# A change to a kernel

A Trainium2 kernel in Tile. Each change is traced through the code before it is run; then its result is given, and at the end why.

## The inputs

From the reference program:

~~~python
D_MODEL = 1024
BATCH = 1
SEQ = 512
DEPTH = 1
HG_HEADS = 4
HG_HEAD_K = 128
HG_HEAD_V = 128
HG_KEY = HG_HEADS * HG_HEAD_K
HG_VAL = HG_HEADS * HG_HEAD_V
GLA_HEADS = 4
GLA_HEAD_K = 64
GLA_HEAD_V = 128
GLA_KEY = GLA_HEADS * GLA_HEAD_K
GLA_VAL = GLA_HEADS * GLA_HEAD_V
GLA_GATE_RANK = 16
GLA_GATE_NORMALIZER = 16.0
MIX_WIDTH = HG_VAL + GLA_VAL
IN_SPLITS = (HG_KEY, HG_KEY, HG_VAL, HG_VAL, GLA_KEY, GLA_KEY, GLA_VAL, GLA_GATE_RANK, GLA_VAL)
IN_WIDTH = sum(IN_SPLITS)
CHUNK = 64
PEER_HEADS = 8
PEER_N_KEYS = 128
PEER_N_EXPERTS = PEER_N_KEYS * PEER_N_KEYS
PEER_QUERY_DIM = 256
PEER_HALF = PEER_QUERY_DIM // 2
PEER_TOPK = 16
PEER_BLOCK = 128
EPS = 1e-6
D_MIX = D_MODEL
HEAD_DIM = 64
RET_WIDTH = D_MIX // 2
SB_WIDTH = D_MIX - RET_WIDTH
N_RET_HEADS = RET_WIDTH // HEAD_DIM
N_SB_HEADS = SB_WIDTH // HEAD_DIM
RET_CHUNK = 128
SB_BLOCK = 128
ROPE_BASE = 10000.0
IN_COLS = 4 * RET_WIDTH + 3 * SB_WIDTH
N_KEYS = 128
N_EXPERTS = N_KEYS * N_KEYS
def setup_inputs(seed=0):
    out = dict(first_inputs(seed))
    for name, value in second_inputs(seed + 1).items():
        if name != "x":
            out[name + "_2"] = value
    return out
def setup_inputs(seed=0):
    import zlib
    import numpy as np
    out = dict(_drawn_inputs(seed))
    spreads = {}
    factors = {'hg_lower_logits': 3.486,
     'hg_norm_g': 2.736,
     'sb_q_gain_2': 2.977,
     'sb_k_gain_2': 3.081,
     'gla_norm_g': 3.164,
     'norm2_g': 2.691}
    for name, (base, spread) in spreads.items():
        noise = np.random.default_rng([zlib.crc32(name.encode()), seed]).standard_normal(out[name].shape)
        drawn = base * np.exp(spread * noise) if base else spread * noise
        out[name] = __import__('jax').numpy.asarray(drawn.astype(out[name].dtype))
    for name, factor in factors.items():
        out[name] = (out[name] * factor).astype(out[name].dtype)
    return out
~~~

## The kernel

This version passes the check below. Parts that the changes do not touch are left out, as marked.

~~~python
from contextlib import ExitStack
from itertools import zip_longest
import numpy as np
import concourse.bacc as bacc
import concourse.bass as bass
import concourse.tile as tile
from concourse import mybir
from concourse.bass_utils import run_bass_kernel_spmd
F32 = mybir.dt.float32
F32R = mybir.dt.float32r
BF16 = mybir.dt.bfloat16
I32 = mybir.dt.int32
# ... lines 13 to 18 left out
T = 512
NT = 4
D = 1024
NK = 8
EPS = 1e-6
NE = 128
SPANS = (64, 32, 16, 8, 4, 2, 1)
STAIR = ((0, 1, 16), (1, 1, 8), (2, 1, 5), (3, 1, 4), (4, 1, 3), (5, 3, 2), (8, 8, 1))
NCAND = sum(n * m for _, n, m in STAIR)
GRP = 2
NEARLY = 28
NHELD = 0
# ... lines 31 to 36 stand in the diff
YS = 2
YH = 1
LP0 = 4
OB = 5
SLAB = 32
RAW = 4
XB = 8
MP1 = 1
MP2 = 2
# ... lines 46 to 54 left out
SHP = 3
RP_ACT = (0, 512, 1024)
PICK_MM = (45, 30, 30) + 8 * (27,) + (54,)
QUAD_MM = 13
LAST_MM = 8
PK = 2
LAG = 3
DOT = 2
POOL_L = 1
POOL_EQ = 9
GEND = 6
VD = 2
TD = T - 128
class K:
    def __init__(self, ctx, tc, a):
        self.tc, self.nc, self.a = tc, tc.nc, a
        nc = self.nc
        self.const = ctx.enter_context(tc.tile_pool(name="const", bufs=1))
        self.strm = ctx.enter_context(tc.tile_pool(name="strm", bufs=2))
        self.ps = ctx.enter_context(tc.tile_pool(name="ps", bufs=2, space=PSUM))
        self.dram = ctx.enter_context(tc.tile_pool(name="dram", bufs=1, space=DRAM))
# ... lines 76 to 83 left out
        self.XH = c.tile([128, NK, T], F32R, name="XH")
        self.XL = c.tile([128, NK, T], F32R, name="XL")
    def mm_tile(self, name, shape=(128, 512), tag="mm"):
        return self.ps.tile(list(shape), F32, name=name, tag=tag, bufs=4 if tag == "mm" else 2)
    def mm3(self, out, lH, lL, rH, rL, start, stop):
        mm = self.nc.tensor.matmul
        mm(out, lH, rH, start=start, stop=False)
        mm(out, lH, rL, start=False, stop=False)
        mm(out, lL, rH, start=False, stop=stop)
    def split(self, H, L, src, engine=None):
        self.nc.scalar.activation(H, src, AF.Copy)
        return (engine or self.nc.vector).tensor_tensor(L, src, H.bitcast(F32), op=ALU.subtract)
    def ln_exp(self):
        self.nc.scalar.preload_act_table_set("natural_log_exp_and_others")
    def rstd(self, pool, y, n, name, eps=EPS):
        nc, g = self.nc, y.shape[1]
# ... lines 100 to 105 left out
        else:
            e = eps if len(eps.shape) == 2 else r.rearrange("p (c h) -> p c h", c=eps.shape[1])
            nc.vector.scalar_tensor_tensor(e, e, 1.0 / n, eps, op0=ALU.mult, op1=ALU.add)
        nc.gpsimd.tensor_tensor(r, r, self.mhalf.to_broadcast([128, g]), op=ALU.pow)
# ... lines 110 to 116 left out
        self.nc.scalar.activation(junk, src, AF.Square, scale=1.0 / 32, accum_out=out)
    def turn(self, xn, t):
        nc, c = self.nc, slice(t * 128, (t + 1) * 128)
        for half in range(2):
# ... lines 121 to 125 left out
            H, L = (x[:, 4 * half:4 * half + 4, c] for x in (self.XH, self.XL))
            nc.scalar.activation(H, p, AF.Copy)
            nc.vector.tensor_tensor(L, p, H.bitcast(F32), op=ALU.subtract)
    def half_mean(self, pool, t, half):
        rs = pool.tile([128, 1], F32, name=f"rh{t}", tag="rrh", bufs=NT)
        j = pool.tile([128, D], F32, name="rsj", tag="rsj", bufs=1)
        self.square_mean(rs, j[:, :512], half)
        return rs
    def rms_rows(self, pool, t, row, gain, out=None, shift=None, known=None):
        nc = self.nc
        rs = pool.tile([128, 1], F32, name=f"rs{t}", tag="rrs", bufs=NT)
        j = pool.tile([128, D], F32, name="rsj", tag="rsj", bufs=1)
        o = 512 if known is not None else 0
        self.square_mean(rs, j[:, o:], row[:, o:])
        yield
        if known is None:
            nc.vector.tensor_scalar(rs, rs, EPS, None, op0=ALU.add)
        else:
            nc.vector.scalar_tensor_tensor(rs, rs, EPS, known, op0=ALU.add, op1=ALU.add)
        nc.gpsimd.tensor_tensor(rs, rs, self.mhalf, op=ALU.pow)
        if out is None:
            out = pool.tile([128, D], F32, name=f"xn{t}", tag="xn", bufs=NT)
        yield
        for c in HALVES:
            c = slice(*c)
            nc.vector.scalar_tensor_tensor(out[:, c], row[:, c], rs, gain[:, c], op0=ALU.mult, op1=ALU.mult)
            if shift is not None:
                (nc.gpsimd if t < SHP else nc.vector).tensor_tensor(out[:, c], out[:, c], shift[:, c], op=ALU.add)
        yield
        self.turn(out, t)
class Steps:
    def __init__(self, gens=()):
        self.waiting, self.live, self.ready = list(gens), [], 0
    def add(self, gen):
        self.waiting.append(gen)
    def step(self):
        if self.waiting:
            self.live.append(self.waiting.pop(0))
        going = [g for g in self.live[::-1] if next(g, g) is not g][::-1]
        self.ready += len(self.live) - len(going)
        self.live = going
    def until(self, n=NT):
        while self.ready < n:
            self.step()
# ... lines 170 to 176 stand in the diff
        n = self.at
        if n < len(self.srcs):
            self.raw[n] = self.K_.strm.tile([128, 1024], F32, name="sr", tag="raw", bufs=RAW)
            self.K_.nc.sync.dma_start(self.raw[n], self.srcs[n])
            self.at += 1
    def ready(self, n):
        K_, nc = self.K_, self.K_.nc
        while self.cut <= min(n, len(self.srcs) - 1):
# ... lines 185 to 190 stand in the diff
            (nc.gpsimd if self.on_pool(self.cut) else nc.vector).tensor_tensor(L, raw, H.bitcast(F32), op=ALU.subtract)
            self.part[self.cut] = H, L
# ... lines 193 to 199 stand in the diff
        self.items, self.at, self.gen = [], 0, None
    def add(self, gen, gate=lambda: True):
        self.items.append((gen, gate))
    def step(self):
        while self.at < len(self.items) and self.items[self.at][1]():
            if next(self.items[self.at][0], self) is not self:
                return True
            self.at += 1
        return False
    def run(self, count):
        for _ in range(count):
            if not self.step():
                return
    def need(self, item):
        while self.at <= item and self.step():
            pass
    def wait(self, item):
        self.need(item)
        while self.at <= item:
            yield
            self.need(item)
def weave(chains, filler, per, lag):
    live = []
    while chains or live:
        if chains and (not live or len(live) == 1 and live[0][1] >= lag):
            live.append([chains.pop(0), 0])
        for c in list(live):
            if next(c[0], c) is c:
# ... lines 228 to 230 left out
def columns(K_, ws, n, done):
    H, L = ws.take(n)
    p = K_.mm_tile("pc", tag="u")
    for k in range(NK):
        s = slice(k * 128, (k + 1) * 128)
        for i, (w, x) in enumerate(((H, K_.XH), (H, K_.XL), (L, K_.XH))):
            K_.nc.tensor.matmul(p, w[:, s], x[:, k, :], start=k == 0 and i == 0, stop=k == NK - 1 and i == 2)
            yield
    done(p)
def token_rows(K_, ws, n, XH, XL, tags, done, between=iter(()), steps=None, tail=False, order=range(NK)):
    outs = [K_.mm_tile(f"tr{t}", tag=tags[t]) for t in range(NT)]
    def part(u, t, w):
        for j in range(2):
            n, k = 2 * u + j, order[2 * u + j]
            s, c = slice(t * 128, (t + 1) * 128), slice(j * 512, (j + 1) * 512)
            K_.mm3(outs[t], XH[:, k, s], XL[:, k, s], w[0][:, c], w[1][:, c], n == 0, n == NK - 1)
        if u == 3:
            done(t, outs[t])
    for pair, together in ((0, steps is not None), (2, tail)):
        if together:
            w = [ws.take(n + pair), ws.take(n + pair + 1, False)]
            for t in range(NT):
                if steps:
                    steps.until(t + 1)
                for i in range(2):
                    part(pair + i, t, w[i])
            next(between, None)
        else:
            for u in (pair, pair + 1):
                w = ws.take(n + u)
                for t in range(NT):
                    part(u, t, w)
                next(between, None)
class Product:
    def __init__(self, K_, ws, n, XH, XL, order=range(NK)):
        self.K_, self.ws, self.n, self.XH, self.XL, self.order = K_, ws, n, XH, XL, order
# ... lines 267 to 278 left out
def gated_linear(K_, pool, q, k, lg, heads, vt, masks, ones, done, qz=None, through=None):
# ... lines 280 to 292 left out
        by = lambda x: x.rearrange("p (b t) -> p b t", t=2 * s)
# ... lines 294 to 309 left out
        for i, (r0, rn, _) in enumerate(heads):
            nc.scalar.activation(qz[r0:r0 + rn, i], q[r0:r0 + rn], AF.Copy)
    for _ in range(SY):
# ... lines 313 to 318 left out
    for _ in range(SZ):
# ... lines 320 to 327 left out
    S = []
    PT = [pool.tile([128, NT, 128], F32, name=f"PT{i}", tag=f"PT{i}", bufs=2) for i in range(nh)]
    for li, s in enumerate(levels):
# ... lines 331 to 342 left out
        for i, (r0, rn, _) in enumerate(heads):
            if s:
                p4 = p[:, i * 256:(i + 1) * 256].rearrange("p (c t) -> p c t", c=NT)
            else:
                p = K_.mm_tile("psc")
                for c in range(NT):
                    cs = slice(c * 128, (c + 1) * 128)
# ... lines 350 to 353 left out
            elif s == 64:
                nc.scalar.activation(PT[i][0:64, :, 64:128], p4[0:64], AF.Copy)
            elif s == 32:
# ... lines 357 to 359 left out
            else:
                odd = lambda x: x.rearrange("p c (b t) -> p c b t", t=2 * s)[:, :, :, s:]
                m = odd(masks[:, li:li + 1, :].to_broadcast([128, NT, 128]))
# ... lines 363 to 372 left out
        if li in (3, 4, 5):
# ... lines 374 to 376 left out
            S.append(pool.tile([128, vn], F32, name=f"S{c}", tag=f"S{c}", bufs=2))
# ... lines 378 to 385 left out
    for i, (r0, rn, vb) in enumerate(heads):
        po = K_.mm_tile("po", tag="acc")
        for c in range(NT):
            cs = slice(c * 128, (c + 1) * 128)
            nc.tensor.matmul(po[:, cs], PT[i][:, c], vt[c][:, vb * 128:(vb + 1) * 128], start=True, stop=c == 0)
            if c:
                nc.tensor.matmul(po[:, cs], qe[r0:r0 + rn, cs], S[c - 1][r0:r0 + rn, i * 128:(i + 1) * 128],
                                 start=False, stop=True)
        tails.append(done(i, po))
        next(tails[-1])
# ... lines 396 to 405 stand in the diff
    lgt = load("lgt", [128, 2, 4], a["hg_lower_logits"])
# ... lines 407 to 418 stand in the diff
    le = pool.tile([128, 2, 4], F32, name="le")
    nc.vector.tensor_tensor(le, lgt, lm[:, None, :].to_broadcast([128, 2, 4]), op=ALU.subtract)
    nc.scalar.activation(le, le, AF.Exp)
    ls = pool.tile([128, 4], F32, name="ls")
    nc.vector.tensor_tensor(ls, le[:, 0], le[:, 1], op=ALU.add)
    lb = pool.tile([128, 4], F32, name="lb")
# ... lines 425 to 429 left out
    hn = pool.tile([128, 2], F32, name="hn")
    nc.vector.tensor_scalar(hn, hng, 0.5, None, op0=ALU.mult)
    vg = [pool.tile([128, 512], F32, name=f"vg{t}") for t in range(NT)]
    tl = lambda name, bufs=2: pool.tile([128, T], F32, name=name, tag=name, bufs=bufs)
# ... lines 434 to 438 left out
    def low_rank():
        p = K_.mm_tile("plow", tag="u")
        for k in range(NK):
            K_.mm3(p[:16, :], wlh[:, k * 16:(k + 1) * 16], wll[:, k * 16:(k + 1) * 16],
                   K_.XH[:, k, :], K_.XL[:, k, :], k == 0, k == NK - 1)
        nc.scalar.activation(low, p[:16, :], AF.Copy)
    key2 = [pool.tile([128, 2, T], F32, name=f"key{i}", tag=f"key{i}") for i in range(2)]
    keys = [key2[hd // 2][:, hd % 2] for hd in range(4)]
    logs = [pool.tile([128, T], F32, name=f"log{hd}") for hd in range(6)]
    def forget(hd):
        def f(p):
            nc.scalar.activation(keys[hd], p, AF.Tanh, scale=0.5)
            nc.vector.tensor_scalar(keys[hd], keys[hd], om[:, hd:hd + 1], lb[:, hd:hd + 1], op0=ALU.mult, op1=ALU.add)
        return f
    with K_.tc.manual_schedule():
        token_rows(K_, ws, 4, K_.XH, K_.XL, ["acc", "acc", "mm", "mm"], v_done(vg))
        low_rank()
        ab = []
        for pr in range(2):
            pz = K_.mm_tile("pz")
            nc.tensor.matmul(pz, wgu[:, pr * 128:(pr + 1) * 128], low, start=True, stop=True)
            ab.append(tl("o"))
# ... lines 461 to 474 left out
    raw, gate = {}, {}
    def keep(key, scale=1.0):
# ... lines 477 to 534 left out
def by_halves(K_, ws, steps):
    w, out = [], [K_.mm_tile("qy") for _ in range(2)]
    for half in range(2):
# ... lines 538 to 541 left out
        for (H, L), p in zip(w, out):
            for k in range(NK):
                s = slice(k * 128, (k + 1) * 128)
                K_.mm3(p[:, c], H[:, s], L[:, s], K_.XH[:, k, c], K_.XL[:, k, c], k == 0, k == NK - 1)
            if half:
                ws.ready(ws.cut)
    return out
def top_k(K_, pool, ws, first, subk, TV, TI, side):
    nc = K_.nc
    def scores(hp, qT):
# ... lines 552 to 555 left out
        S = [sc[:, t * 128:(t + 1) * 128] for t in range(NT)]
        V, X = ([y[t][:, hp // 2, hp % 2, :] for t in range(NT)] for y in (TV, TI))
        rest = [pool.tile([128, 128], F32, name="rest", tag="rest", bufs=NT) for _ in range(NT)]
        for lo in (0, 8):
# ... lines 560 to 563 left out
            if lo == 0:
                for t in range(NT):
                    nc.vector.match_replace(rest[t], V[t][:, 0:8], S[t], -3.0e38)
                S = rest
    last = None
    for hp in range(16):
        if hp < len(first):
            p = first[hp]
        else:
            H, L = ws.take(hp)
            p = K_.mm_tile("qy")
            for k in range(NK):
                s = slice(k * 128, (k + 1) * 128)
                K_.mm3(p, H[:, s], L[:, s], K_.XH[:, k, :], K_.XL[:, k, :], k == 0, k == NK - 1)
        qT = pool.tile([128, T], F32, name="qT", tag="qT", bufs=2)
        nc.scalar.activation(qT, p, AF.Copy)
        if last:
            scores(hp - 1, last)
        if side:
            side(hp - 16, pool)
        last = qT
    yield
    scores(15, last)
# ... lines 587 to 593 stand in the diff
    for src, dst in ((TV, cand), (TF, code)):
        o = 0
        for a0, n, m in STAIR:
            nc.vector.tensor_tensor(
                dst[:, :, o:o + n * m].rearrange("p h (n m) -> p h n m", m=m),
                src[:, :, 0, a0:a0 + n][:, :, :, None].to_broadcast([128, 8, n, m]),
                src[:, :, 1, 0:m][:, :, None, :].to_broadcast([128, 8, n, m]), op=ALU.add)
# ... lines 601 to 603 left out
    for h0 in (0, 4):
        heads = range(h0, h0 + 4)
        rest = [t([128, NCAND], f"rest{h % 4}") for h in heads]
# ... lines 607 to 619 left out
    nc.vector.tensor_copy(posf, pos.rearrange("p h k -> p (h k)"))
    g = t([128, 128], "g") if keep is None else keep[1]
    g3 = g.rearrange("p (h k) -> p h k", h=8)
    nc.vector.tensor_tensor(g3, best, best[:, :, 0:1].to_broadcast([128, 8, 16]), op=ALU.subtract)
    waiting = []
    def reduced():
        q, eq = waiting.pop(0)
# ... lines 627 to 633 stand in the diff
        if waiting:
            reduced()
        waiting.append((q, eq))
        if q == 3:
            nc.scalar.activation(g, g, AF.Exp)
        if q % QY == QY - 1:
            yield
    reduced()
    sm = t([128, 8], "sm")
    nc.vector.tensor_reduce(sm, g3, axis=AX.X, op=ALU.add)
    nc.vector.reciprocal(sm, sm)
    nc.vector.tensor_tensor(g3, g3, sm[:, :, None].to_broadcast([128, 8, 16]), op=ALU.mult)
    if keep is not None:
        nc.vector.tensor_copy(keep[0], posf)
        return
    sel = t([128, 2, 128], "sel")
    i1, i2 = sel[:, 0], sel[:, 1]
# ... lines 651 to 660 left out
    out.append(idx)
class Gathered:
    def __init__(self, K_, pool, rows, hn, U, V):
        self.K_, self.rows, self.hn, self.U, self.V = K_, rows, hn, U, V
        t = lambda n, c, dt=F32: pool.tile([128, c], dt, name=n)
        self.ids, self.g, self.a = t("gid", 128, I32), t("gg", 128), t("ga", 128)
        self.n, self.queue = 0, []
    def fetch(self, upto):
        while self.n < min(256, upto):
            v, s = divmod(self.n, 128)
            r = self.rows.tile([128, D], F32, name="gr", tag="gr", bufs=5)
            self.K_.nc.gpsimd.indirect_dma_start(out=r, out_offset=None, in_=self.V if v else self.U,
                                                 in_offset=bass.IndirectOffsetOnAxis(ap=self.ids[:, s:s + 1], axis=0))
            self.queue.append((v, s, r))
            self.n += 1
    def use(self, upto):
        nc = self.K_.nc
        while self.queue and self.n - len(self.queue) < upto:
            v, s, r = self.queue.pop(0)
            w = self.a[:, s:s + 1]
            if not v:
                nc.vector.scalar_tensor_tensor(r, r, 1.0, self.hn, op0=ALU.mult, op1=ALU.mult, accum_out=w)
# ... lines 683 to 696 left out
        self.K_, self.ws, self.first, self.order, self.tile, self.done = K_, ws, first, order, tile, done
        self.mm = 0
    def run(self, count):
        K_, nc = self.K_, self.K_.nc
        for _ in range(count):
# ... lines 702 to 719 left out
def when():
    n = NE // GRP
    early = [p + FRONT for p in spread(NEARLY, n - FRONT)]
    return early, [p for p in range(n) if p not in early]
def in_order():
    return [g * GRP + j for part in when() for g in part for j in range(GRP)]
class Ahead:
    def __init__(self, K_, wq, sub, U, bufs):
        pool = lambda name: K_.tc.tile_pool(name=name, bufs=1, reuse_waits="tile", side="right")
        self.best, self.query = ExitStack(), ExitStack()
        tv = self.best.enter_context(pool("tv"))
        self.TV = [tv.tile([128, 8, 2, 16], F32, name=f"TV{t}") for t in range(NT)]
        self.TI = [tv.tile([128, 8, 2, 16], U32, name=f"TI{t}") for t in range(NT)]
        self.qp = self.query.enter_context(pool("qy"))
        self.subk = self.qp.tile([128, 16, 128], F32, name="subk")
        self.ws = Stream(K_, [wq[hp] for hp in range(16)] + [U[e] for e in in_order()],
                         lambda i: i >= LP0 and i < 16 + GRP * NEARLY and i % POOL_L == 0, self.qp, 2, bufs)
        K_.nc.sync.dma_start(self.subk, sub)
        self.ws.ready(1)
def peer(K_, ctx, hn, ah, first, V, UN, VN, side, end):
    nc, tc = K_.nc, K_.tc
    slabs = TD // SLAB
    gd = K_.dram.tile([slabs, 128, NE, SLAB], F32, name="gd", tag="gd", bufs=2)
    ad = K_.dram.tile([NE, 128, TD], F32, name="ad", tag="ad", bufs=2)
    inner = ExitStack()
    gp = ctx.enter_context(tc.tile_pool(name="gt", bufs=1, reuse_waits="tile"))
    pool = inner.enter_context(tc.tile_pool(name="pe", bufs=1, reuse_waits="tile"))
    n = NE // GRP
    early, late = when()
    held = [early[i] for i in spread(NHELD, NEARLY)]
    A = {}
    def a_tile(e):
        if e // GRP in held:
            return pool.tile([128, TD], F32, name=f"A{e}", tag=f"A{e}", bufs=1)
        return pool.tile([128, TD], F32, name="A", tag="A", bufs=GRP * (FRONT + 2))
    def done(e, t):
        p = e // GRP
        if p in early and p not in held:
            nc.sync.dma_start(ad[e], t)
        else:
            A[e] = t
    inw = Inward(K_, ah.ws, 16, in_order(), a_tile, done)
    gat = Gathered(K_, gp, pool, hn, UN, VN)
    TV, TI = ah.TV, ah.TI
    with ah.best as c1:
        with ah.query:
# ... lines 766 to 771 stand in the diff
        for i, _ in enumerate(zip_longest(*picks[:2])):
            inw.run(PICK_MM[min(i, len(PICK_MM) - 1)])
        gat.fetch(2)
        for t in range(1, NT):
            idx, waiting, fresh_ = found[t - 1], [], []
            ahead = picks[t + 1] if t + 1 < NT else iter(())
            for q in range(32 + LAG):
                if q < 32:
                    o1 = tk.tile([128, 4, 128], F32, name="o1", tag="o1", bufs=OB)
                    o2 = tk.tile([128, 4, 128], F32, name="o2", tag="o2", bufs=OB)
                    x = slice(4 * q, 4 * q + 4)
                    for o, i in ((o1, 0), (o2, 1)):
                        nc.vector.tensor_tensor(o, K_.iota[:, None, :].to_broadcast([128, 4, 128]),
                                                idx[:, i, x][:, :, None].to_broadcast([128, 4, 128]), op=ALU.is_equal)
                    fresh_.append((o1, x))
                while len(fresh_) > MLAG or q >= 32 and fresh_:
                    o, y = fresh_.pop(0)
                    nc.gpsimd.tensor_tensor(o, o, idx[:, 2, y][:, :, None].to_broadcast([128, 4, 128]), op=ALU.mult)
                if q < 32:
                    waiting.append((o1, o2))
                    if q % DOT == DOT - 1:
                        gat.use(gat.n - 2)
                        gat.fetch(gat.n + 1)
                    if q % PK == 0:
                        next(ahead, None)
                    inw.run(QUAD_MM if t + 1 < NT else LAST_MM)
                if q < LAG:
                    continue
                r = q - LAG
                o1, o2 = waiting.pop(0)
                p = K_.mm_tile("pg")
                for i in range(4):
                    nc.tensor.matmul(p[:, i * 128:(i + 1) * 128], o2[:, i], o1[:, i], start=True, stop=True)
                y = 4 * r % SLAB
                if y == 0:
                    st = tk.tile([128, 128, SLAB], F32, name="st", tag="st", bufs=2)
                nc.scalar.activation(st[:, :, y:y + 4].rearrange("p i t -> p t i"),
                                     p.rearrange("p (t i) -> p t i", t=4), AF.Copy)
                if y == SLAB - 4:
                    for i in range(0, 128, 32):
                        nc.scalar.dma_start(gd[((t - 1) * 128 + 4 * r) // SLAB, :, i:i + 32], st[:, i:i + 32])
            for _ in ahead:
                pass
        inw.run(GRP * NEARLY * 24 - inw.mm)
    pv = inner.enter_context(tc.tile_pool(name="pv", bufs=1, reuse_waits="tile", side="right"))
    gat.acc, gat.acc2 = (pv.tile([128, D], F32, name=x) for x in ("gacc", "gacc2"))
    acc = [K_.mm_tile(f"acc{i}", tag="mm" if i < 4 else "acc") for i in range(6)]
    G, W, vraw, vpart = {}, {}, {}, {}
    def load_g(q):
        if q < NE // 4:
            G[q] = pv.tile([128, slabs, 4, SLAB], F32, name="G", tag="G", bufs=2)
            nc.sync.dma_start(G[q].rearrange("p s a t -> p s (a t)"),
                              gd[:, :, 4 * q:4 * q + 4, :].rearrange("s p a t -> p s (a t)"))
    def load_a(p):
        if p in early and p not in held:
            for e in range(p * GRP, (p + 1) * GRP):
                A[e] = a_tile(e)
                nc.sync.dma_start(A[e], ad[e])
    def load_v(i):
        if i < 2 * n:
            vraw[i] = pv.tile([128, GRP, 512], F32, name="vr", tag="vr", bufs=4)
            nc.sync.dma_start(vraw[i], V[i // 2, i % 2])
    def split_v(i):
        if i < 2 * n:
            vpart[i] = [pv.tile([128, GRP, 512], F32R, name=x, tag=x, bufs=3) for x in ("VH", "VL")]
            K_.split(*vpart[i], vraw.pop(i))
            load_v(i + 4)
    def weigh(p, j):
        e = p * GRP + j
        if e < NE:
            w = pv.tile([128, TD], F32, name="W", tag="W", bufs=2)
            W[e] = [pv.tile([128, TD], F32R, name=x, tag=x, bufs=3 * GRP) for x in ("WH", "WL")]
            nc.vector.tensor_tensor(w.rearrange("p (s t) -> p s t", s=slabs),
                                    A.pop(e).rearrange("p (s t) -> p s t", s=slabs), G[e // 4][:, :, e % 4, :], op=ALU.mult)
            K_.split(*W[e], w)
    fresh = lambda p: p in late
    inw.run(24 * GRP)
# ... lines 849 to 851 left out
    inw.run(24 * GRP)
# ... lines 853 to 860 left out
    def tile(kind):
        if kind == "row":
            return pool.tile([128, D], F32, name="gr", tag="gr", bufs=5)
        return pv.tile([128, GRP, 512], F32, name="vr", tag="vr", bufs=4).rearrange("p j c -> p (j c)")
    for p in range(n - 1):
# ... lines 866 to 891 left out
        if p == n - 3:
# ... lines 893 to 895 left out
            steps = Steps([end.rows(0, [gat.acc])])
# ... lines 897 to 908 left out
def ada_block(K_, b, raw, cs, mod):
    K_.nc.vector.scalar_tensor_tensor(raw, raw, 1.0, cs, op0=ALU.mult, op1=ALU.mult, accum_out=mod[:, b:b + 1])
# ... lines 911 to 935 left out
OUT_ORDER = (0, 1, 4, 5, 2, 6, 3, 7)
# ... lines 937 to 942 left out
BANKS = ((0, SPAN[:1]), (512, SPAN[1:3]), (1024, SPAN[3:]))
def mixer2(K_, stack, pool, rv, cos, sin, MH, ML, ws, out):
    nc, a, tc = K_.nc, K_.a, K_.tc
    def load(name, shape, src):
        t = pool.tile(shape, F32, name=name)
        nc.scalar.dma_start(t, src)
        return t
# ... lines 950 to 967 left out
    gates, raw, used = [], {}, set()
    def gate_done(p):
        gates.append(pool.tile([128, T], F32, name=f"gate{len(gates)}"))
# ... lines 971 to 1009 left out
    def keep(key, scale=1.0):
# ... lines 1011 to 1033 left out
        for I in range(NT):
# ... lines 1035 to 1044 left out
    def strict(P, at, op=ALU.is_gt):
        nc.gpsimd.affine_select(P[:, at:at + 128], P[:, at:at + 128], pattern=[[1, 128]], base=0,
                                channel_multiplier=-1, compare_op=op, fill=0.0)
    def retention(pr, rest):
# ... lines 1049 to 1059 left out
        for i in range(2):
            hd, r = 2 * pr + i, slice(64 * i, 64 * i + 64)
            P.append(tl(f"rP{i}", 1280, bufs=1))
            for out in scores(x[1], x[0], r, "acc"):
                lo, _, p = out[-1]
# ... lines 1065 to 1093 left out
    def stick_head(hd, W):
# ... lines 1095 to 1099 left out
        parts = lambda name, n: [tmp.tile([128, n], F32R, name=name + x, tag=name + x, bufs=1) for x in "HL"]
        Y, U = {}, {}
        W.append(e)
        for b in (2, 1, 0, None):
# ... lines 1104 to 1118 left out
            if b != 2:
                o = 2 if b == 1 else 1 if b == 0 else 0
                lo, _ = BANKS[o]
# ... lines 1122 to 1163 left out
        H, L = MH[:, 4 + pr, :], ML[:, 4 + pr, :]
        nc.scalar.activation(H, p, AF.Copy, scale=sg[:, 2:3])
        nc.vector.scalar_tensor_tensor(L, p, sg[:, 2:3], H.bitcast(F32), op0=ALU.mult, op1=ALU.subtract)
    def stick():
        live, W = [], None
        for n in range(4 * 8 + 12):
            if n < 32 and n % 4 == 0:
                W = W if n % 8 else []
                live.append(stick_head(n // 4, W))
            live = [g for g in live if next(g, g) is not g]
            yield
    def ret():
        tail, rest = iter(()), []
        for pr in range(4):
            for _ in retention(pr, rest):
                next(tail, None)
                yield
            yield from tail
            tail = rest.pop()
# ... lines 1183 to 1187 left out
def body(tc, a, out, stop=None):
    nc = tc.nc
    with ExitStack() as ctx:
        k = K(ctx, tc, a)
        c = k.const
        hd = k.dram.tile([NT, 128, D], F32, name="hd")
        x2 = k.dram.tile([NT, 128, D], F32, name="x2")
# ... lines 1195 to 1200 stand in the diff
        def gain_row(pool, src, name):
            g = pool.tile([128, D], F32, name=name)
            nc.scalar.dma_start(g, src.to_broadcast([128, D]))
            return g
        def row(o, n):
            nc.sync.dma_start(o, modd[8 * n:8 * n + 8, :].rearrange("(x b) p -> x (b p)", x=1).to_broadcast([128, D]))
            return o
        def values(dst):
            def f(t, p):
# ... lines 1210 to 1221 stand in the diff
                nc.sync.dma_start(xs[0], a["x"][0])
                g1 = gain_row(pool, a["norm1_g"], "g1")
                ws = Stream(k, [a["w1_mv"][i] for i in range(8)] + [a["w1_ct"][i] for i in first_order()]
                            + [a["w1_out"][i] for i in range(8)], lambda i: 2 < i < 29 and i % MP1 == 0, pool, 2, 4, 2)
                for t in range(1, NT):
# ... lines 1227 to 1232 stand in the diff
                next(norms[0])
                next(norms[0])
# ... lines 1235 to 1245 stand in the diff
            nc.scalar.dma_start(grow, a["c_grow"])
            gf = gain_row(ada, a["norm_f_g"], "gf")
# ... lines 1248 to 1254 stand in the diff
            h = [pool.tile([128, D], F32, name=f"h{t}") for t in range(NT)]
# ... lines 1256 to 1271 stand in the diff
            for t in range(NT):
                add(0)(t, prod.outs[t])
            ws.ready(33)
            ah = Ahead(k, a["peer_w_q"], a["peer_sub_keys"], a["peer_u"], 6)
            token_rows(k, ws, 32, MH, ML, ["acc", "acc", "mm", "mm"], add(1), tail=True)
            first = by_halves(k, ah.ws, steps)
# ... lines 1278 to 1284 stand in the diff
            if step == -15:
                nc.scalar.activation(cs, cs, AF.Silu)
            while summing:
                b, raw = summing.pop(0)
                nc.scalar.activation(raw, raw, AF.Copy, accum_out=mod[:, b:b + 1])
            while loaded:
                b, raw = loaded.pop(0)
                if step < 0 and b % 2:
                    nc.gpsimd.tensor_tensor(raw, raw, cs, op=ALU.mult)
# ... lines 1294 to 1305 stand in the diff
                    nc.vector.tensor_scalar(s, s, 1.0, None, op0=ALU.add)
                    nc.vector.tensor_tensor(s, s, ng[:, i], op=ALU.mult)
                p = k.mm_tile("mt", tag="u")
                nc.tensor.transpose(p[:48, :128], mod, k.ident)
                m = wide(pool)
                nc.scalar.activation(m[:48, :128], p[:48, :128], AF.Copy)
                nc.sync.dma_start(modd, m[:48, :128])
                row(cs, 1)
                sh.append(row(wide(pool), 0))
        class Between:
            def start(self, tile):
                self.tile, self.h, self.out = tile, [], []
                for t in range(NT):
# ... lines 1319 to 1325 stand in the diff
            def rows(self, t, parts):
                h, n = self.h[t], D // len(parts)
                for i, p in enumerate(parts):
                    s = h[:, i * n:(i + 1) * n]
                    nc.vector.tensor_tensor(s, s, p, op=ALU.add)
                yield
# ... lines 1332 to 1338 stand in the diff
                nc.vector.tensor_scalar(v[:, 0:1], v[:, 0:1], EPS, None, op0=ALU.add)
                nc.vector.scalar_tensor_tensor(v[:, 1:2], v[:, 0:1], EPS, v[:, 1:2], op0=ALU.mult, op1=ALU.add)
# ... lines 1341 to 1347 stand in the diff
                k.turn(h, t)
                self.out.append((t, hg, v))
            def close(self, steps):
                self.first = []
                token_rows(k, self.ws, 0, k.XH, k.XL, ["mm"] * 4, lambda *p: self.first.append(p), steps=steps)
                for t, hg, v in self.out:
                    nc.scalar.activation(hg, hg, AF.Copy, scale=v[:, 0:1])
                    nc.sync.dma_start(x2[t], hg)
        end = Between()
        peer(k, c2, hn, ah, first, a["peer_v"], a["peer_u_rows"], a["peer_v_rows"], side, end)
        c2.close()
# ... lines 1359 to 1362 left out
        ws = end.ws
        c2 = ExitStack()
        with ExitStack() as c1:
            mp = pool_of(c1, "mp2")
            MH = mp.tile([128, NK, T], F32R, name="MH")
            ML = mp.tile([128, NK, T], F32R, name="ML")
            cos, sin = mp.tile([128, T], F32, name="cos"), mp.tile([128, T], F32, name="sin")
            rv = [mp.tile([128, 512], F32, name=f"rv{t}") for t in range(NT)]
            for t, p in end.first:
                by = lambda x: x.rearrange("p (h d) -> p h d", h=8)
                nc.vector.tensor_tensor(by(rv[t]), by(p), grow[:, t, :, None].to_broadcast([128, 8, 64]), op=ALU.mult)
            ms.close()
            with ExitStack() as c3:
                pool = pool_of(c3, "mx2")
                prod = Product(k, ws, 28, MH, ML, OUT_ORDER)
                mixer2(k, c3, pool, rv, cos, sin, MH, ML, ws, prod)
            ms.enter_context(tc.manual_schedule())
            pool = pool_of(c1, "po2")
            h = [pool.tile([128, D], F32, name=f"h{t}") for t in range(NT)]
            hn = pool_of(c2, "gt2", side="right").tile([128, D], F32, name="ghn")
# ... lines 1383 to 1389 stand in the diff
                    m = pool.tile([128, 512], F32, name="m", tag="m", bufs=2)
# ... lines 1391 to 1400 stand in the diff
            for t in range(NT):
                add(0)(t, prod.outs[t])
            ws.ready(33)
            ah = Ahead(k, a["peer_w_query_2"], a["peer_sub_keys_2"], a["peer_down_2"], 4)
            token_rows(k, ws, 32, MH, ML, ["acc", "acc", "mm", "mm"], add(1), tail=True, order=OUT_ORDER)
            first = by_halves(k, ah.ws, steps)
            for t in range(NT):
                nc.sync.dma_start(x3[t], h[t])
        class Last:
            def start(self, tile):
                self.tile, self.h = tile, []
                for t in range(NT):
                    self.h.append(tile("row"))
                    nc.sync.dma_start(self.h[t], x3[t])
                self.gate = row(tile("row"), 5)
            def ahead(self):
                pass
            def rows(self, t, parts):
                y, n = self.tile("wide"), D // len(parts)
# ... lines 1420 to 1427 left out
            def close(self, steps):
                steps.until()
        peer(k, c2, hn, ah, first, a["peer_up_2"], a["peer_down_rows"], a["peer_up_rows"], None, Last())
        c2.close()
        ms.close()
def pack_ct(w):
    n = w.shape[1] // 128
    return np.ascontiguousarray(w.reshape(NK, 128, n, 128).transpose(2, 1, 0, 3)).reshape(n, 128, 1024)
def pack_mv(w):
    m = w.shape[1] // 512
    return np.ascontiguousarray(w.reshape(4, 2, 128, m, 512).transpose(3, 0, 2, 1, 4)).reshape(m * 4, 128, 1024)
def pack_keys(k):
    return np.ascontiguousarray(k.reshape(16, 128, 128).transpose(2, 0, 1))
def pack_u(u):
    return np.ascontiguousarray(u.reshape(NE, 128, NK, 128).transpose(0, 3, 2, 1)).reshape(NE, 128, 1024)
# ... lines 1443 to 1457 left out
def arrays_of(inp):
# ... lines 1459 to 1462 left out
    hq, hf, hi, hg, gq, gk, gv, gl, gg = (w[:, o[i]:o[i + 1]] for i in range(9))
# ... lines 1464 to 1514 left out
~~~

## The check

Each version is built for the chip and then run in the instruction-level simulator with its race detector on. The run must end, and the outputs must be finite and agree with the reference within bounds. A version can fail by a data race, a semaphore race, a deadlock, NaN or inf, wrong values, a read of memory that it has not written, or a refusal by the build. The simulator fills memory that was never written with NaN and refuses most reads of bytes that still belong to an earlier tile. Tile gives a tile its slot at its first write; tiles of one tag take their slots in the order in which the code first writes them, while other ready work may be reordered; a deadlock over slots is found when the kernel is built.

## Change 1, to the kernel above

~~~diff
--- before.py
+++ after.py
@@ -31,6 +31,13 @@
 FRONT = 4
 MLAG = 1
 QY = 1
+EB = 2
+UNT = 1
+LP2 = 4
+HGP = (0, 1, 2)
+ADA = (8, 7, 7)
+ADA0 = 0
+SHB = (0,)
 HALVES = ((0, 512), (512, 1024))
 S1 = 2
 YR = 2
@@ -170,7 +177,7 @@
 class Stream:
     def __init__(self, K_, srcs, on_pool=lambda n: False, own=None, count=0, bufs=0, start=RAW):
         self.K_, self.srcs, self.on_pool, self.own, self.count, self.own_bufs = K_, srcs, on_pool, own, count, bufs
-        self.raw, self.part, self.at, self.cut = {}, {}, 0, 0
+        self.raw, self.part, self.at, self.cut, self.until = {}, {}, 0, 0, 0
         while self.at < min(start, len(srcs)):
             self.load()
     def load(self):
@@ -185,6 +192,8 @@
             raw = self.raw.pop(self.cut)
             if self.cut < self.count:
                 H, L = (self.own.tile([128, 1024], F32R, name=f"u{i}", tag="aw", bufs=self.own_bufs) for i in "HL")
+            elif self.cut < self.until and self.cut % 3 == 2:
+                H, L = (self.more.tile([128, 1024], F32R, name=f"u{i}", tag=f"m{i}", bufs=1) for i in "HL")
             else:
                 H, L = (K_.strm.tile([128, 1024], F32R, name=f"u{i}", tag=f"s{i}", bufs=2) for i in "HL")
             nc.scalar.activation(H, raw, AF.Copy)
@@ -193,7 +202,7 @@
             self.cut += 1
             self.load()
     def take(self, n, ahead=True):
-        self.ready(n + ahead)
+        self.ready(n + ahead + (ahead and n + 2 < self.until))
         return self.part.pop(n)
 class Filler:
     def __init__(self):
@@ -396,10 +405,10 @@
     while tails:
         yield
         tails = [g for g in tails if next(g, g) is not g]
-def mixer1(K_, pool, vh, MH, ML, ws, out):
+def mixer1(K_, keep_, pool, vh, MH, ML, ws, out):
     nc, a = K_.nc, K_.a
     def load(name, shape, src, dt=F32):
-        t = pool.tile(shape, dt, name=name)
+        t = keep_.tile(shape, dt, name=name)
         nc.scalar.dma_start(t, src)
         return t
     masks = load("masks", [128, 6, 128], a["c_levels"])
@@ -407,12 +416,11 @@
     hng = load("hng", [128, 2], a["mix_norm_g"])
     wgu = load("wgu", [16, 256], a["gla_w_gate_up"])
     bg = load("bg", [128, 2], a["gla_b_gate"])
-    wlow = pool.tile([128, T], F32, name="o", tag="o", bufs=2)[:, :NK * 16]
-    nc.scalar.dma_start(wlow, a["w_low"])
-    ones = pool.tile([128, 128], F32, name="ones")
+    wlow = load("wlow", [128, NK * 16], a["w_low"])
+    ones = keep_.tile([128, 128], F32, name="ones")
     nc.gpsimd.memset(ones, 1.0)
-    wlh = pool.tile([128, NK * 16], F32R, name="wlh")
-    wll = pool.tile([128, NK * 16], F32R, name="wll")
+    wlh = keep_.tile([128, NK * 16], F32R, name="wlh")
+    wll = keep_.tile([128, NK * 16], F32R, name="wll")
     K_.split(wlh, wll, wlow)
     lm = pool.tile([128, 4], F32, name="lm")
     nc.vector.tensor_tensor(lm, lgt[:, 0], lgt[:, 1], op=ALU.max)
@@ -587,7 +595,7 @@
 def pick(K_, pool, TV, TI, out, keep=None, x=""):
     nc = K_.nc
     t = lambda shape, n, dt=F32, bufs=1: pool.tile(shape, dt, name=n, tag="pk_" + n + x, bufs=bufs)
-    TF = t([128, 8, 2, 16], "TF")
+    TF = TI.bitcast(F32)
     nc.vector.tensor_copy(TF, TI)
     nc.vector.tensor_scalar(TF[:, :, 0, :], TF[:, :, 0, :], 128.0, None, op0=ALU.mult)
     cand, code = t([128, 8, NCAND], "cand"), t([128, 8, NCAND], "code")
@@ -627,7 +635,7 @@
         nc.vector.tensor_reduce(posf[:, q * 16:(q + 1) * 16], eq, axis=AX.X, op=ALU.add)
     for q in range(8):
         s = slice(q * 16, (q + 1) * 16)
-        eq = pool.tile([128, 16, NCAND], F32, name="eq", tag="eq", bufs=3)
+        eq = pool.tile([128, 16, NCAND], F32, name="eq", tag="eq", bufs=EB)
         nc.vector.tensor_tensor(eq, posf[:, s][:, :, None].to_broadcast([128, 16, NCAND]),
                                 K_.iota[:, None, :NCAND].to_broadcast([128, 16, NCAND]), op=ALU.is_equal)
         (nc.gpsimd if q % POOL_EQ == 0 else nc.vector).tensor_tensor(eq, eq, code[:, q:q + 1, :].to_broadcast([128, 16, NCAND]), op=ALU.mult)
@@ -766,6 +774,7 @@
             for _ in top_k(K_, ah.qp, ah.ws, first, ah.subk, TV, TI, side):
                 inw.run(24)
         tk = c1.enter_context(tc.tile_pool(name="tk", bufs=1, reuse_waits="tile", side="right"))
+        ah.ws.more, ah.ws.until = tk, 16 + GRP * NEARLY - UNT
         found = []
         picks = [pick(K_, tk, TV[0], TI[0], None, (gat.ids, gat.g), "0")]
         picks += [pick(K_, tk, TV[t], TI[t], found) for t in range(1, NT)]
@@ -1195,6 +1204,8 @@
         x3 = k.dram.tile([NT, 128, D], F32, name="x3")
         grow = c.tile([128, NT, 8], F32, name="grow")
         modd = k.dram.tile([48, 128], F32, name="modd")
+        mod = c.tile([128, 48], F32, name="mod")
+        left = list(range(48))
         ms=ExitStack(); ms.enter_context(tc.manual_schedule())
         def pool_of(stack, name, **kw):
             return stack.enter_context(tc.tile_pool(name=name, bufs=1, reuse_waits="tile", **kw))
@@ -1210,12 +1221,35 @@
                 nc.scalar.activation(dst[t], p, AF.Copy)
             return f
         junk = lambda pool: pool.tile([128, D], F32, name="rsj", tag="rsj", bufs=1)
+        def early_ada(pool):
+            cs = pool.tile([128, D], F32, name="cs2")
+            nc.sync.dma_start(cs, a["c"].to_broadcast([128, D]))
+            th = pool.tile([128, D], F32, name="th", tag="rsj", bufs=1)
+            raw = []
+            def load(n):
+                for _ in range(n):
+                    b = left.pop(0)
+                    raw.append((b, pool.tile([128, D], F32, name="ar", tag="ar", bufs=max(ADA))))
+                    nc.sync.dma_start(raw[-1][1], a["ada_w"][b])
+            load(ADA[0])
+            yield
+            nc.scalar.activation(th, cs, AF.Tanh, scale=0.5)
+            nc.vector.scalar_tensor_tensor(cs, th, 1.0, cs, op0=ALU.add, op1=ALU.mult)
+            for n in ADA[1:] + (0,):
+                now, raw = raw, []
+                for b, r in now:
+                    ada_block(k, b, r, cs, mod)
+                load(n)
+                yield
+            nc.vector.tensor_scalar(mod[:, :sum(ADA)], mod[:, :sum(ADA)], 0.5, None, op0=ALU.mult)
         c2 = ExitStack()
         with ExitStack() as c1:
             mp = pool_of(c1, "mp1")
             MH = mp.tile([128, NK, T], F32R, name="MH")
             ML = mp.tile([128, NK, T], F32R, name="ML")
             vh = [mp.tile([128, 512], F32, name=f"vh{t}") for t in range(NT)]
+            cm = ExitStack()
+            mc = pool_of(cm, "mc")
             with ExitStack() as c0:
                 pool = pool_of(c0, "nm1")
                 xs = [pool.tile([128, D], F32, name=f"x{t}") for t in range(NT)]
@@ -1227,6 +1261,9 @@
                     nc.sync.dma_start(xs[t], a["x"][t])
                     if t < NT - 1:
                         ws.load()
+                early = early_ada(pool)
+                if ADA0:
+                    next(early)
                 norms = [k.rms_rows(pool, t, xs[t], g1) for t in range(NT)]
                 next(norms[0])
                 ws.ready(0)
@@ -1235,11 +1272,14 @@
                 ws.ready(1)
                 for _ in range(S1):
                     next(norms[1])
-                token_rows(k, ws, 0, k.XH, k.XL, ["mm"] * 4, values(vh), steps=Steps(norms))
+                token_rows(k, ws, 0, k.XH, k.XL, ["mm"] * 4, values(vh), early, Steps(norms))
+                for _ in early:
+                    pass
             ms.close()
             with tc.tile_pool(name="mx1", bufs=1, reuse_waits="tile") as pool:
                 prod = Product(k, ws, 28, MH, ML)
-                mixer1(k, pool, vh, MH, ML, ws, prod)
+                mixer1(k, mc, pool, vh, MH, ML, ws, prod)
+            cm.close()
             ms.enter_context(tc.manual_schedule())
             ada = pool_of(c2, "ada", side="right")
             hn = ada.tile([128, D], F32, name="ghn")
@@ -1248,7 +1288,6 @@
             cs = gain_row(ada, a["c"], "cs")
             ab = ada.tile([128, 48], F32, name="ab")
             nc.scalar.dma_start(ab, a["ada_b"])
-            mod = ada.tile([128, 48], F32, name="mod")
             ng = ada.tile([128, 2, NK], F32, name="ng")
             nc.scalar.dma_start(ng, a["norm_gain_2"])
             pool = pool_of(c1, "po1")
@@ -1256,16 +1295,14 @@
             for t in range(NT):
                 nc.sync.dma_start(h[t], a["x"][t])
             g2 = gain_row(pool, a["norm2_g"], "g2")
-            steps, known = Steps(), []
+            steps = Steps()
             def add(half):
                 def f(t, p):
                     s = h[t][:, half * 512:(half + 1) * 512]
                     nc.vector.tensor_tensor(s, s, p, op=ALU.add)
                     if half:
-                        steps.add(k.rms_rows(pool, t, h[t], g2, hn if t == 0 else None, None, known[t]))
+                        steps.add(k.rms_rows(pool, t, h[t], g2, hn if t == 0 else None, None, k.half_mean(pool, t, h[t][:, :512])))
                         steps.step()
-                    else:
-                        known.append(k.half_mean(pool, t, s))
                 return f
             for _ in prod.parts([3]):
                 pass
@@ -1278,7 +1315,7 @@
             for t in range(NT):
                 nc.sync.dma_start(hd[t], h[t])
         sh = []
-        loaded, left = [], list(range(48))
+        loaded = []
         wide = lambda pool, bufs=2: pool.tile([128, D], F32, name="aw", tag="aw", bufs=bufs)
         summing = []
         def side(step, pool):
@@ -1294,12 +1331,12 @@
                     summing.append((b, raw))
                 else:
                     ada_block(k, b, raw, cs, mod)
-            if -15 <= step < -2 or step >= 0:
+            if -15 <= step < -2:
                 for b in left[:2]:
-                    raw = wide(pool, 6 if step < 0 else 2)
+                    raw = wide(pool, 6)
                     nc.sync.dma_start(raw, a["ada_w"][b])
                     loaded.append((left.pop(0), raw))
-            if step == 27:
+            if step == 3:
                 nc.vector.tensor_tensor(mod, mod, ab, op=ALU.add)
                 for i in range(2):
                     s = mod[:, 24 * i + 8:24 * i + 16]
@@ -1319,7 +1356,7 @@
                     self.h.append(tile("row"))
                     nc.sync.dma_start(self.h[t], hd[t])
                 self.ws = Stream(k, [a["w2_mv"][i] for i in range(16)] + [a["w2_ct"][i] for i in second_order()]
-                                 + [a["w2_out"][i] for i in range(8)], lambda i: i < 29 and i != 2 and i % MP2 == 0)
+                                 + [a["w2_out"][i] for i in range(8)], lambda i: LP2 < i < 29 and i % MP2 == 0)
                 self.junk = tile("row")
             def ahead(self):
                 self.ws.ready(1)
@@ -1332,7 +1369,7 @@
                 v = ada.tile([128, 2], F32, name="v", tag="v", bufs=NT)
                 k.square_mean(v[:, 0:1], self.junk, h)
                 hg = self.tile("wide")
-                (nc.vector if t == NT - 1 else nc.gpsimd).tensor_tensor(hg, h, gf, op=ALU.mult)
+                (nc.gpsimd if t in HGP else nc.vector).tensor_tensor(hg, h, gf, op=ALU.mult)
                 yield
                 k.square_mean(v[:, 1:2], self.junk, hg)
                 yield
@@ -1341,7 +1378,7 @@
                 nc.gpsimd.tensor_tensor(v, v, k.mhalf.to_broadcast([128, 2]), op=ALU.pow)
                 yield
                 nc.vector.scalar_tensor_tensor(h, hg, v[:, 1:2], cs, op0=ALU.mult, op1=ALU.mult)
-                (nc.gpsimd if t == 0 else nc.vector).tensor_tensor(h, h, sh[0], op=ALU.add)
+                (nc.gpsimd if t in SHB else nc.vector).tensor_tensor(h, h, sh[0], op=ALU.add)
                 yield
                 if t == 0:
                     yield
@@ -1383,7 +1420,7 @@
             for t in range(NT):
                 nc.sync.dma_start(h[t], x2[t])
             g1, shift, scale = (row(pool.tile([128, D], F32, name=f"row{i}"), i) for i in (2, 3, 4))
-            steps, known = Steps(), []
+            steps = Steps()
             def add(half):
                 def f(t, p):
                     c_ = slice(half * 512, (half + 1) * 512)
@@ -1391,10 +1428,8 @@
                     nc.vector.tensor_tensor(m, p, g1[:, c_], op=ALU.mult)
                     (nc.vector if half else nc.gpsimd).tensor_tensor(h[t][:, c_], h[t][:, c_], m, op=ALU.add)
                     if half:
-                        steps.add(k.rms_rows(pool, t, h[t], scale, hn if t == 0 else None, shift, known[t]))
+                        steps.add(k.rms_rows(pool, t, h[t], scale, hn if t == 0 else None, shift, k.half_mean(pool, t, h[t][:, :512])))
                         steps.step()
-                    else:
-                        known.append(k.half_mean(pool, t, h[t][:, c_]))
                 return f
             for _ in prod.parts([3]):
                 pass
~~~

### Trace

1. The hunks in order.
 - Constants: EB, UNT, LP2, HGP, ADA, ADA0 and SHB are added.
 - `Stream`: gains `until`, plus pool `more` with tags `mH`/`mL` at one buffer each.
 - `take`: may ready one part further.
 - `mixer1`: its small loads move to pool `mc`.
 - `pick`: `TF` becomes a view of `TI`; tag `eq` goes from 3 slots to EB=2.
 - `peer`: sets `more` and `until`.
 - `mod` and `left`: move up to the start of `body`.
 - `early_ada`: new, with tiles `cs2`, `th`, and `ar` on 8 slots.
 - `half_mean`: called later.
 - `side`: finishes at step 3.
 - The rest: engine choices in `Between` and in the second stream.

2. `early_ada` counts. `token_rows` with `steps` calls `next(between, None)` once after pair 0, then once each after units 2 and 3, so three times.
 - First: load 8. Second: tanh, 8 blocks, load 7. Third: 7 blocks, load 7.
 - `for _ in early` then does the last 7 blocks, and the 0.5 scaling follows.
 - That makes 22 blocks, and `sum(ADA)` is 22. Each load follows the blocks that free its slots, so 8 `ar` slots suffice.
 - `(tanh(c/2)+1)*c`, halved afterwards, is silu. `th` shares tag `rsj`, whose norm users were all emitted before the first call.

3. `side` counts. Steps -15 to -3 are 13 trips of two blocks, 26 in all, and 22+26=48. The last pair is consumed at step -2. An odd block put in `summing` is reduced at step -1. So `mod` is complete before step 3 adds `ab`. `cs` is overwritten by `row(cs, 1)` only after its last block reader, and the two `aw` tiles left at step 3 are `m` and `sh[0]`, for two slots. Every column has a writer before the transpose.

4. Space in `nm1`, in bytes per partition.
 - XH and XL: 32768. `strm` raw and parts: 32768. `mp1`: 40960.
 - `nm1`: x 16384, g1 4096, own parts 16384, rsj 4096, xn 16384, cs2 4096, ar 32768, small statistics 128, giving 94336.
 - `mc`: masks 3072, wgu 1024, wlow 512, ones 512, wlh and wll 1024, small ones 96, giving 6240.
 - Sum: 207072 of about 212,800, which leaves about 5,700 for the other constants. Their lines are partly left out; the printed `grow` and `mod` need about 320. No overflow is shown.

5. `TF = TI.bitcast(F32)` with `tensor_copy(TF, TI)`: does an in-place conversion corrupt? Source and destination have the same 4-byte elements at identical addresses. The hazard the Trainium skill's page on VectorE gives for the two-port mode is a partial overlap, where one half's write meets unread source. With zero shift, each element is written only after its own read. Each `TI[t]` is picked once. The copied values are the same as before, so this closes.

6. `Stream` with `until` = 16+56-1 = 71: do three parts fit? In the steady state parts n, n+1, n+2 have one index equal to 2 mod 3, so two lie in `s` and one in `m`. At the first trip, `top_k` has yielded once, so `inw.run(24)` has consumed part 16 and readied 17, assuming one take per 24 matmuls (`Inward.run` is left out). `take(17)` then readies 19. Parts 18 and 19 are both `s`; 18 takes the slot of 16 and 19 that of 17, whose matmuls are traced afterwards. The write of H 19 is on ScalarE, and the readers of 17 are on TensorE with inputs already written. So this is a wait across engines, and the printed lines show no cycle. At the end, `take(70)` readies 71 into the slot of 69, already consumed. A middle trip, `take(19)`, readies 21 into the slot of 18, also consumed.

7. Tag `eq` with two slots: who holds them? Its tag carries no suffix `x`, unlike the `t(...)` helper's tags, so `picks[0]` and `picks[1]` share it through `tk`. They run in lockstep in `for i, _ in enumerate(zip_longest(*picks[:2]))`. Both execute the same generator with the same yields through the `q` loop, one per q since QY=1. The `PICK_MM` entries, 3+8+1, agree with eight such trips.

8. The trips by hand, in issue order.
 - pick 0, q=0: write A0 (slot 0), multiply, `waiting` is empty, append, yield.
 - pick 1, q=0: write B0 (slot 1), multiply, append, yield. `waiting` is a separate list in each pick.
 - pick 0, q=1: `eq` A1 is first written by the `is_equal` on `nc.vector`. Both slots are held, and the older belongs to A0.
 - The read that frees A0 is the `tensor_reduce` in `reduced()`, called after A1's `is_equal` and multiply.

 With three slots, A1 took slot 2, then A0 was reduced, then B1 took slot 0; that order worked. With two, A1's write needs A0's reduction or B0's, and both stand behind it.

9. Can another engine or order break it? A0's reduction is `nc.vector.tensor_reduce`, and A1's `is_equal` is also `nc.vector`. The Trainium skill's PSUM page says VectorE's queue is strict FIFO, so in the written order the reduction cannot pass the waiting write. Only a scheduler that lifts A0's or B0's reduction ahead would escape. The region lies inside `ms.enter_context(tc.manual_schedule())`, entered before the `ada` pool and closed after `peer`; this points to the written order. How freely that mode reorders is not printed. B1 would meet the same demand with B0. Picks 2 and 3 run singly: q+1 is written while q is held, so two slots are enough there.

10. Remaining places.
 - `half_mean` now runs when the second half is added. It reads columns 0 to 511, finished by `add(0)`, and `rms_rows` squares the other half from offset 512; `known` arrives before its use.
 - `HGP`, `SHB` and `LP2` only move SBUF tensor operations between VectorE and GpSimd; none touches PSUM.
 - `mc` closes after `mixer1` ends, so its tiles outlive their readers.

11. Weighing. The counts of `mod`, the in-place conversion and the moved loads close. The early-ready of part 19 is only a delay. The first serious fault is the shared `eq` tag at two slots: the first write of pick 0's second `eq` waits on a reduction queued behind it on the same engine. The forecast is a slot deadlock found at the build, with the remaining chance resting on the scheduler moving that ready reduction forward.

Verdict before the run: it deadlocks (chance of passing: 27 in 100).

### Result

The version deadlocked.

~~~text
DeadlockException: Deadlock detected!
Tile eq_4243 (needed by I-4244, InstTensorTensor from kernel.py::639) is waiting for a slot of tag 'eq' (without tag= or offset=, a tile's tag is its name) of pool 'tk' (bufs=2); all of that tag's slots are held by eq_4196, eq_4203.
If the tiles on a line above must be live at the same time, raise bufs= for their tag or give some of them another tag.
  line 1546, in kernel: with tile.TileContext(nc) as tc:
~~~

## Trying a fix

Step 8 found it. `eq_4243`, needed by I-4244 at line 639, the `is_equal`, is pick 0's second `eq`; `eq_4196` and `eq_4203` are the two picks' first ones. Reducing before the next `eq` is written frees a slot and keeps `EB = 2`.

~~~diff
--- before.py
+++ after.py
@@ -636,10 +636,10 @@
     for q in range(8):
         s = slice(q * 16, (q + 1) * 16)
+        if waiting:
+            reduced()
         eq = pool.tile([128, 16, NCAND], F32, name="eq", tag="eq", bufs=EB)
         nc.vector.tensor_tensor(eq, posf[:, s][:, :, None].to_broadcast([128, 16, NCAND]),
                                 K_.iota[:, None, :NCAND].to_broadcast([128, 16, NCAND]), op=ALU.is_equal)
         (nc.gpsimd if q % POOL_EQ == 0 else nc.vector).tensor_tensor(eq, eq, code[:, q:q + 1, :].to_broadcast([128, 16, NCAND]), op=ALU.mult)
-        if waiting:
-            reduced()
         waiting.append((q, eq))
         if q == 3:
~~~

Each pick now reduces its previous `eq` before it writes the next, so the two picks together hold at most two slots, and the slot order A0, B0, A1, B1 is met. The reduction writes other columns of `posf` than the comparison reads. Only the first product is on GpSimd, and it was issued earlier. No space is added. The remaining risk is a fault the deadlock hid, such as a space total or the early parts of `Stream`. Chance of passing: 79 in 100.

The patched version passed the check.

The pass bears out the cause: with `EB = 2` kept, reducing before the write ends the slot deadlock, so the patch cures the fault for the check. The patched version was not run on a chip. Given up is an overlap: VectorE's second `is_equal` in each pick now stands behind a reduction that waits for the GpSimd product of q=0.

## Why change 1 failed

The deciding rule comes from the code's order and the message: under `manual_schedule`, the live tiles of a tag may not exceed `bufs` when the read that frees one is queued behind the waiting write on the same engine. Each generator that carries a tile across its `yield` adds to that count. Before the change `bufs=3` protected these lines, with one slot for each pick's carried tile and one for the tile being written.

On a chip. The build stops while the instructions are being ordered, so no program exists and nothing reaches a chip.

The trace in hindsight. Steps 7 and 8 decided it and hold. Step 10 is wrong in a detail that did not matter: `HGP = (0, 1, 2)` and `SHB = (0,)` choose the same engines as the lines they replace, so of the three only `LP2` moves work, the subtractions of parts 0 and 4 of the second stream, from GpSimd to VectorE. The result settles step 9's doubt: the ordering did not lift the reduction ahead of the write. Recounted and standing: 22 early blocks plus 26; 207072 bytes, with about 5,700 left; `until` of 71. Step 6 rested on `Inward.run`, which is left out, for one take per 24 matmuls; steps 3 and 4 rested partly on unprinted lines. The failing version's build stopped before any execution; the patched version ran with the in-place conversion, the early blocks and the extra parts of `Stream` in it, and passed.

To carry over. When a change lowers `bufs` of a tag written inside generators that are run in lockstep, count the tiles held across each yield in all of them, plus the one being written before the next release, and see whether that release is queued behind the write on its engine.
